# A change to a kernel

A Trainium2 kernel in Tile for eight cores. Each change is traced through the code before it is run; then its result is given, and at the end why.

## The inputs

From the reference program:

~~~python
D_MODEL = 1024
BATCH = 1
SEQ = 256
DEPTH = 1
CHUNK = 64
Q_BLOCK = 128
EPS = 1e-6
N_HEADS = 16
N_KV_HEADS = 4
HEAD_DIM = 64
ROPE_DIM = HEAD_DIM // 4
ROPE_THETA = 500000.0
IDX_HEADS = 8
IDX_DIM = 64
TOPK_MAX = 256
SSD_D_INNER = 2 * D_MODEL
SSD_HEAD_DIM = 64
SSD_HEADS = SSD_D_INNER // SSD_HEAD_DIM
SSD_GROUPS = 4
SSD_STATE = 128
SSD_CONV = 4
SSD_XBC = SSD_D_INNER + 2 * SSD_GROUPS * SSD_STATE
N_EXPERT_GROUPS = 4
EXPERTS_PER_GROUP = 8
EXPERT_TOPK = 2
EXPERT_HIDDEN = 256
Q_W = N_HEADS * HEAD_DIM
KV_W = N_KV_HEADS * HEAD_DIM
IQ_W = IDX_HEADS * IDX_DIM
SPLITS = (Q_W, KV_W, KV_W, IQ_W, IDX_DIM, IDX_HEADS, SSD_D_INNER, SSD_XBC, SSD_HEADS, D_MODEL, D_MODEL)
IN_PROJ_W = sum(SPLITS)
kernel_name = "hybrid_dsa_ssd_hiermoe_block"
~~~

The reference program's inputs, by name, type and shape, before any split over the cores:

~~~text
x: bfloat16 [1, 256, 1024]
attn_norm: bfloat16 [1, 1024]
w_in: bfloat16 [1, 1024, 9320]
q_norm: bfloat16 [1, 64]
k_norm: bfloat16 [1, 64]
idx_k_norm: bfloat16 [1, 64]
conv_w: bfloat16 [1, 4, 3072]
conv_b: bfloat16 [1, 3072]
dt_bias: bfloat16 [1, 32]
a_log: bfloat16 [1, 32]
d_skip: bfloat16 [1, 32]
ssd_norm: bfloat16 [1, 2048]
w_attn_branch: bfloat16 [1, 1024, 1024]
w_ssd_branch: bfloat16 [1, 2048, 1024]
w_out: bfloat16 [1, 1024, 1024]
ffn_norm: bfloat16 [1, 1024]
w_route_group: bfloat16 [1, 1024, 4]
b_route_group: bfloat16 [1, 4]
w_route_expert: bfloat16 [1, 1024, 32]
b_route_expert: bfloat16 [1, 32]
w_gate: bfloat16 [1, 4, 8, 1024, 256]
w_up: bfloat16 [1, 4, 8, 1024, 256]
w_down: bfloat16 [1, 4, 8, 256, 1024]
~~~

## The kernel

This version passes the check below. Parts that the changes do not touch are left out, as marked.

~~~python
import numpy as np
import concourse.bass as bass
from concourse import mybir
from concourse.kernels.custom_comms import mesh
F32 = mybir.dt.float32
BF = mybir.dt.bfloat16
ACT = mybir.ActivationFunctionType
ALU = mybir.AluOpType
AX = mybir.AxisListType
G = [list(range(8))]
C8 = ("core_a", "core_b", "hbm")
NEG = -1.0e30
EPS = 1e-6
CAP = 80
def input_shard_spec():
    return {
        "w_attn_branch": (None, C8, None),
        "w_ssd_branch": (None, C8, None),
        "w_gate": (None, ("core_a", "core_b"), "hbm", None, None),
        "w_up": (None, ("core_a", "core_b"), "hbm", None, None),
        "w_down": (None, ("core_a", "core_b"), "hbm", None, None),
    }
def _tables():
    half = 8
    inv = np.float32(500000.0) ** (-np.arange(half, dtype=np.float32) * np.float32(2.0) / np.float32(16))
    ang = np.arange(256, dtype=np.float32)[:, None] * inv[None, :].astype(np.float32)
    c, s = np.cos(ang.astype(np.float64)), np.sin(ang.astype(np.float64))
# ... lines 28 to 63 left out
    cs4 = np.stack([np.tile(cos_[:, own], (1, 1, 4)) for cos_ in (cos2, sin2)], 2)
# ... lines 65 to 71 left out
    return tab, adm8, cs4.reshape(128, 4096).astype(np.float32), tabb, pair.astype(np.float32), np.tile(np.arange(1, 257), (128, 1))
def kernel(tc, ins, outs):
    nc = tc.nc
    V, S, P, T, Q = nc.vector, nc.scalar, nc.gpsimd, nc.tensor, nc.sync
# ... lines 76 to 89 left out
    with tc.sbuf_pool(name="sb", bufs=1) as sb, tc.sbuf_pool(name="sp_", bufs=12) as sp_, tc.sbuf_pool(name="lp_", bufs=4) as lp_, tc.psum_pool(name="pp", bufs=8) as pp:
        def st(name, shape, dt=F32, tag=None):
            return sb.tile(shape, dt, name=name, tag=tag or name)
        def tm(name, shape, dt=F32):
            n = int(np.prod(shape[1:])) * (4 if dt == F32 else 2)
            assert n <= 2048
            return (lp_ if n > 1024 else sp_).tile(shape, dt, name=name, tag="x")
        def ps(name, dt=F32):
            return pp.tile([128, 512 if dt == F32 else 1024], dt, name=name, tag="b")
# ... lines 99 to 105 left out
        S.dma_start(out=gAb[:], in_=ins["attn_norm"][0].rearrange("(k p) -> p k", p=128))
        S.dma_start(out=tabb[:, 0:128], in_=tabb_d[:, 0:128])
        wi = ins["w_in"][0].rearrange("(k p) n -> p k n", p=128)
        def wload(name, off, n, tag=None):
            w = st(name, [128, 8, n], BF, tag=tag)
            Q.dma_start(out=w[:], in_=wi[:, :, bass.ds(off, n)])
            return w
        gB1 = st("gB1", [128, 3, 64], BF)
        S.dma_start(out=gB1[:, 0, :], in_=ins["idx_k_norm"][:, :].to_broadcast([128, 64]))
# ... lines 115 to 171 left out
        wgu = st("wgu", [128, 4, 2, 8, 256], BF)
        wg = [wgu[:, e, 0] for e in range(4)]
        wu = [wgu[:, e, 1] for e in range(4)]
        def loads0():
            V.memset(wgu[:, :, :, 0, 0:1], 0.0)
            V.memset(wdA[:, 0:2, 0, 0:1], 0.0)
            Q.dma_start(out=rb[:, 0:4], in_=ins["b_route_group"][:, :].to_broadcast([32, 4]))
            Q.dma_start(out=rb[:, 4:36], in_=ins["b_route_expert"][:, :].to_broadcast([32, 32]))
            Q.dma_start(out=wrb[:, :, 0:4], in_=ins["w_route_group"][0].rearrange("(k p) n -> p k n", p=128))
            Q.dma_start(out=wrb[:, :, 4:36], in_=ins["w_route_expert"][0].rearrange("(k p) n -> p k n", p=128))
            for e in range(4):
                for w, nm in ((wg[e], "w_gate"), (wu[e], "w_up")):
                    Q.dma_start(out=w, in_=ins[nm][0, 0, e].rearrange("(k p) n -> p k n", p=128))
            load_d(0)
            load_d(1)
        def load_d(e):
            Q.dma_start(out=wd[e], in_=ins["w_down"][0, 0, e].rearrange("(k p) n -> p k n", p=128))
        def loads1():
            P.memset(wdA[:, 2:4, 0, 0:1], 0.0)
            load_d(2)
            load_d(3)
        def last_trigger():
            return next(i for i in reversed(nc.cur_bb.bb.instructions) if "RemoteDMABroadcast" in type(i).__name__)
        o = 0
        def tb(n):
            nonlocal o
            a = tab[:, o:o + n]; o += n
            return a
        ident, perm, c16, s16, u0, sel, mske, msko = [tb(n) for n in (128, 128, 32, 32, 256, 32, 8, 8)]
        tri = u0[:, 0:128]
        identb, neg2 = tabb[:, 0:128], tabb[:, 128:384]
        sel3 = tabb[0:96, 384:896]
        slt = tabb[:, 896:960]
# ... lines 205 to 212 left out
        def rpow(o_, i_, shape_ap):
            P.tensor_tensor(o_, i_, shape_ap, ALU.pow)
        ET = mybir.EngineType
        def projT(name, lhs):
            p_ = ps(name)
            for k in range(8):
                for hl in range(2):
                    T.matmul(p_[:, 0:256], lhsT=lhs(k), rhs=xhl[:, k, hl, :], start=(k == 0 and hl == 0), stop=(k == 7 and hl == 1))
            return p_
        def projN(p_, t, n, w):
            for k in range(8):
                for hl in range(2):
                    T.matmul(p_[:, 0:n], lhsT=xhl[:, k, hl, t * 128:(t + 1) * 128], rhs=w(k), start=(k == 0 and hl == 0), stop=(k == 7 and hl == 1))
# ... lines 226 to 233 left out
        RS = st("RS", [128, 256])
        cc = c16.rearrange("p (t d) -> p t d", t=2)
        sn = s16.rearrange("p (t d) -> p t d", t=2)
        with tc.manual_schedule(engines={ET.PE, ET.Activation, ET.DVE}):
            V.tensor_copy(gA[:], gAb[:])
            for k2 in range(4):
                tp = ps("tp", BF)
                for kk in range(2):
                    for t in range(2):
                        k = 2 * k2 + kk
                        T.transpose(tp[:, kk * 256 + t * 128:kk * 256 + (t + 1) * 128], xt[:, t, k * 128:(k + 1) * 128], identb)
                for kk in range(2):
                    k = 2 * k2 + kk
                    S.activation(xhl[:, k, 0, :], tp[:, kk * 256:(kk + 1) * 256], ACT.Copy, scale=gA[:, k:k + 1])
                for kk in range(2):
                    k = 2 * k2 + kk
# ... lines 250 to 257 left out
            for t in range(2):
                S.activation(junk[:], xt[:, t, :], ACT.Square, accum_out=ss[:, t:t + 1])
                S.activation(A1[:, t, :], pi[t][:, 0:76], ACT.Copy)
            V.tensor_scalar(ms[:], ss[:], 1.0 / 1024, EPS, op0=ALU.mult, op1=ALU.add)
            V.tensor_scalar(es[:], ms[:], EPS, None, op0=ALU.mult)
# ... lines 263 to 280 left out
            S.activation(hs1[:], hs1[:], ACT.Exp, scale=-0.5)
            S.activation(iqs[:], iqp[:, 0:128], ACT.Copy)
            gBi = st("gBi", [128, 64])
            V.tensor_copy(gBi[:], gB1[:, 0, :])
# ... lines 285 to 304 left out
            V.tensor_tensor(iqT[:], iqt1[:], iqt2[:], ALU.add)
            S.activation(RS[:], rsp[:, 0:256], ACT.Copy)
            pB = projT("xp", lambda k: w_B[:, k, :])
            ikT = st("ikT", [128, 256])
            tq = ps("tq")
            for t in range(2):
                for b in range(2):
                    T.matmul(tq[b * 64:(b + 1) * 64, t * 128:(t + 1) * 128], lhsT=A1[:, t, 0:64], rhs=ident, start=True, stop=True)
            S.activation(ikT[:], tq[:, 0:256], ACT.Copy)
            vp2 = ps("vp2", BF)
            for i in range(4):
                T.transpose(vp2[:, 16 * i:16 * i + 5], rw[:, i * 128:(i + 1) * 128], identb[0:5, 0:5])
            vvc = st("vvc", [128, 4, 5])
            iws = st("iws", [128, 2])
# ... lines 319 to 334 left out
            def cv0(i, p_):
                if p_ is None:
                    V.tensor_tensor(xc[:, i, 3:259], xc[:, i, 3:259], RS[:], ALU.mult)
                else:
                    V.tensor_tensor(xc[:, i, 3:259], p_[:, 0:256], RS[:], ALU.mult)
                acc[i] = tm(f"acc{i}", [128, 256])
                S.activation(acc[i][:], xc[:, i, 0:256], ACT.Identity, scale=vvc[:, i, 0:1], bias=vvc[:, i, 4:5])
            def cvj(i, j):
                V.scalar_tensor_tensor(acc[i][:], xc[:, i, j:j + 256], vvc[:, i, j:j + 1], acc[i][:], op0=ALU.mult, op1=ALU.add)
            def cvt(i):
                th = tm(f"th{i}", [128, 256])
                S.activation(th[:], acc[i][:], ACT.Tanh, scale=0.5)
                return th
            def cvs(i, th):
                V.scalar_tensor_tensor(sc[:, i, :], th[:], 1.0, acc[i][:], op0=ALU.add, op1=ALU.mult)
# ... lines 350 to 366 left out
            pC = ps("xp")
            def cproj(ks):
                for k in ks:
                    for hl in range(2):
                        T.matmul(pC[:, 0:256], lhsT=w_C[:, k, :], rhs=xhl[:, k, hl, :], start=(k == 0 and hl == 0), stop=(k == 7 and hl == 1))
# ... lines 372 to 384 left out
            def rnd(n=1):
                for _ in range(n):
                    V.max(m8[:], wk[:])
                    V.match_replace(wk[:], m8[:], wk[:], -3.0e38)
# ... lines 389 to 414 left out
            A = st("A", [128, 2, 3, 64], tag="A")
            VP = st("VP", [128, 2, 2, 128])
            P.memset(VP[:], 0.0)
            for t in range(2):
                S.activation(A[:, t].rearrange("p h d -> p (h d)"), pq[t][:, 0:192], ACT.Copy)
            sq = tm("sq", [128, 2, 3, 64])
            P.tensor_tensor(sq[:], A[:], A[:], ALU.mult)
            for t in range(2):
                for hh in range(2):
                    S.activation(VP[:, t, hh, hh * 64:hh * 64 + 64], pq[t][:, 192:256], ACT.Copy, scale=rstd[:, t:t + 1])
            S.activation(ar[:], att[0:4, 0:256], ACT.Copy)
            V.max(m8[:], wk[:])
            cvj(3, 1)
# ... lines 428 to 438 left out
            for i in range(2):
                S.activation(xc[:, i, 3:259], px[i][:, 0:256], ACT.Copy)
            V.max(m8[:], wk[:])
            cvs(3, th3)
# ... lines 443 to 445 left out
            MB = st("MB", [128, 2, 256], BF)
# ... lines 447 to 476 left out
        with tc.manual_schedule(engines={ET.PE}):
            vp3 = ps("vp3", BF)
            T.transpose(vp3[:, 0:10], vec[:], identb[0:10, 0:10])
            vv = st("vv", [128, 10])
            V.tensor_copy(vv[:], vp3[:, 0:10])
# ... lines 482 to 484 left out
            for k in range(8):
                T.transpose(op_[:, k * 32:(k + 1) * 32], xo[:, k * 128:(k + 1) * 128], identb[0:32, 0:32])
            S.activation(xoT[:].rearrange("p k q -> p (k q)"), op_[:, 0:256], ACT.Copy)
            zs = st("zs", [128, 2, 256], tag="junk")
            for i in range(2):
# ... lines 490 to 503 left out
            V.tensor_copy(hT[:, 0:2, :].rearrange("p h n -> p (h n)"), tq2[0:64, :])
            S.activation(hT[:, 2, :], tk2[0:64, 0:256], ACT.Copy)
            yap = ps("yap")
            nm_ = st("nm_", [128, 2, 2]); sm_ = st("sm_", [128, 2, 2]); rc_ = st("rc_", [128, 2, 2])
            lps, pes = [], []
            for t in range(2):
                n = 128 * (t + 1)
                lp = ps("lp")
                T.matmul(lp[:, 0:2 * n], lhsT=identb, rhs=MB[:, t, 0:n].unsqueeze(1).to_broadcast([128, 2, n]), start=True, stop=False)
                for h in range(2):
                    T.matmul(lp[:, h * n:(h + 1) * n], lhsT=hT[:, h, t * 128:(t + 1) * 128], rhs=hT[:, 2, 0:n], start=False, stop=h == 1)
                lps.append(lp)
            for t in range(2):
                n = 128 * (t + 1)
                lv = lps[t][:, 0:2 * n].rearrange("p (h n) -> p h n", h=2)
                V.reduce_max(nm_[:, t, :], lv, axis=AX.X)
                V.tensor_scalar(nm_[:, t, :], nm_[:, t, :], -1.0, None, op0=ALU.mult)
                pe = tm(f"pe{t}", [128, 2, n])
                for h in range(2):
                    S.activation(pe[:, h, :], lv[:, h, :], ACT.Exp, bias=nm_[:, t, h:h + 1], accum_out=sm_[:, t, h:h + 1])
                V.reciprocal(rc_[:, t, :], sm_[:, t, :])
                for h in range(2):
                    V.tensor_scalar(pe[:, h, :], pe[:, h, :], rc_[:, t, h:h + 1], None, op0=ALU.mult)
                pes.append(pe)
            Gs = st("Gs", [128, 384])
            gp = ps("gp")
            T.matmul(gp[:, 0:256], lhsT=sc[:, 2, 0:128], rhs=sc[:, 3, :], start=True, stop=True)
            gp2 = ps("gp2")
            T.matmul(gp2[:, 0:128], lhsT=sc[:, 2, 128:256], rhs=sc[:, 3, 128:256], start=True, stop=True)
            S.activation(Gs[:, 0:256], gp[:, 0:256], ACT.Copy, scale=0.25)
            S.activation(Gs[:, 256:384], gp2[:, 0:128], ACT.Copy, scale=0.25)
            Xd = st("Xd", [128, 2, 256], tag="xo")
            for t in range(2):
                xtp = ps("xtp")
                for i in range(2):
                    T.transpose(xtp[:, i * 128:(i + 1) * 128], sc[:, i, t * 128:(t + 1) * 128], ident)
                V.tensor_tensor(Xd[:, t, :].rearrange("p (h d) -> p h d", h=4), xtp[:, 0:256].rearrange("p (h d) -> p h d", h=4), dth[:, t, :].unsqueeze(2).to_broadcast([128, 4, 64]), ALU.mult)
            Dc = st("Dc", [128, 2])
            V.tensor_scalar(Dc[0:64, :], hvf[0:64, 2, 0::2], 0.5, None, op0=ALU.mult)
            V.tensor_scalar(Dc[64:128, :], hvf[64:128, 2, 1::2], 0.5, None, op0=ALU.mult)
            dec4 = st("dec4", [128, 4, 384], tag="xo4")
            for h in range(4):
                bp = ps("bp")
                T.matmul(bp[:, 0:256], lhsT=sel3[:, h * 128:(h + 1) * 128], rhs=a3[:], start=True, stop=False)
                T.matmul(bp[:, 256:384], lhsT=sel3[:, h * 128:(h + 1) * 128], rhs=a3[:, 128:256], start=False, stop=False)
                T.matmul(bp[:, 0:128], lhsT=identb, rhs=neg2[:, 0:128], start=False, stop=False)
                T.matmul(bp[:, 256:384], lhsT=identb, rhs=neg2[:, 0:128], start=False, stop=True)
                S.activation(dec4[:, h, 0:256], bp[:, 0:256], ACT.Exp, bias=nac[:, 0, h:h + 1])
                S.activation(dec4[:, h, 256:384], bp[:, 256:384], ACT.Exp, bias=nac[:, 1, h:h + 1])
            gsx = st("gsx", [128, 2, 8, 32])
            GT = st("GT", [128, 2, 8, 32])
            def gate(a):
                gz = tm(f"gz{a}", [128, 256])
                V.tensor_tensor(gz[:], gpp[:, 0:256], RS[:], ALU.mult)
                S.activation(gsx[:, a].rearrange("p s (t q) -> p t s q", t=2), gz[:].rearrange("p (t s q) -> p t s q", t=2, s=8), ACT.Tanh, scale=0.5)
                mesh.tile_mesh_alltoall_device(tc, GT[:, a], gsx[:, a], "R p S f -> S p R f", replica_groups=G, stream=f"g{a}")
            gpp = ps("gpp")
            pTs = []
            for h in range(2):
                for k in range(4 * h, 4 * h + 4):
                    for hl in range(2):
                        T.matmul(gpp[:, 0:256], lhsT=w_g[:, k, 0, :], rhs=xhl[:, k, hl, :], start=(k == 0 and hl == 0), stop=(k == 7 and hl == 1))
                pt = ps("pt")
                T.transpose(pt[:, 0:128], pes[0][:, h, :], ident)
                T.transpose(pt[:, 128:256], pes[1][:, h, 0:128], ident)
                T.transpose(pt[:, 256:384], pes[1][:, h, 128:256], ident)
                pT = tm(f"pT{h}", [128, 384])
                if h:
                    S.activation(pT[:], pt[:, 0:384], ACT.Copy)
                else:
                    V.tensor_copy(pT[:], pt[:, 0:384])
                pTs.append(pT)
            yS = st("yS", [128, 2, 2, 256], BF)
            ysq = st("ysq", [128, 2, 256], tag="rel")
            def ypart(i):
                yp = ps("yp")
                for h2 in range(2):
                    h = 2 * i + h2
                    dec = dec4[:, h, :]
                    (P if h >= 2 else V).tensor_tensor(dec, dec, Gs[:], ALU.mult)
                    oo = yp[h2 * 64:(h2 + 1) * 64, :]
                    T.matmul(oo[:, 0:256], lhsT=Xd[:, 0, h * 64:(h + 1) * 64], rhs=dec[:, 0:256], start=True, stop=False)
                    T.matmul(oo[:, 128:256], lhsT=Xd[:, 1, h * 64:(h + 1) * 64], rhs=dec[:, 256:384], start=False, stop=True)
                ya_ = tm(f"ya{i}", [128, 256])
                V.scalar_tensor_tensor(ya_[:], sc[:, i, :], Dc[:, i:i + 1], yp[:, 0:256], op0=ALU.mult, op1=ALU.add)
                V.tensor_tensor(ya_[:], ya_[:], zs[:, i, :], ALU.mult)
                S.activation(yS[:, i, 0, :], ya_[:], ACT.Copy, scale=gS[:, i:i + 1])
                P.tensor_tensor(ysq[:, i, :], ya_[:], ya_[:], ALU.mult)
                V.scalar_tensor_tensor(yS[:, i, 1, :], ya_[:], gS[:, i:i + 1], yS[:, i, 0, :], op0=ALU.mult, op1=ALU.subtract)
            ypart(0)
            for h in range(2):
                pT = pTs[h]
                T.matmul(yap[:, 0:256], lhsT=VP[:, 0, h, :], rhs=pT[:, 0:256], start=h == 0, stop=False)
                T.matmul(yap[:, 128:256], lhsT=VP[:, 1, h, :], rhs=pT[:, 256:384], start=False, stop=h == 1)
            yA = st("yA", [128, 2, 256], BF)
            S.activation(yA[:, 0, :], yap[:, 0:256], ACT.Copy)
            V.tensor_tensor(yA[:, 1, :], yap[:, 0:256], yA[:, 0, :], ALU.subtract)
        PR = st("PR", [128, 2, 2, 2, 2, 512], BF, tag="big")
        pw = [[st("pw00", [128, 2, 2, 512], BF, tag="xc"), st("pw01", [128, 2, 2, 512], BF, tag="w_x")],
              [st("pw10", [128, 2, 2, 512], BF, tag="w_z"), st("pw11", [128, 2, 2, 512], BF, tag="xt")]]
        sso = st("sso", [128, 2])
        SSo = st("SSo", [128, 2])
        rk = st("rk", [128, 2])
        sS = st("sS", [128, 2, 2, 16], BF)
        wrf = st("wrf", [128, 8, 36])
        sel16 = slt[:, 0:16]
        m1 = st("m1", [128, 8, 32])
        MG = st("MG", [128, 8, 2, 32], BF)
        mm = st("mm", [128, 8, 32])
        x1 = st("x1", [128, 8, 32])
        h16 = st("h16", [128, 8, 32], BF)
        HT = st("HT", [128, 2, 8, 128], BF, tag="xo4")
        sq1 = tm("sq1", [128, 8, 32])
        hg = tm("hg", [128, 8, 32])
        def partial(b, hf, lhs, w, n, mid=None):
            for t in range(2):
                pp_ = ps("pp_")
                for j in range(n):
                    for hl in range(2):
                        T.matmul(pp_[:], lhsT=lhs(j, hl)[:, t * 128:(t + 1) * 128], rhs=w(j)[:, hf * 512:(hf + 1) * 512], start=(j == 0 and hl == 0), stop=(j == n - 1 and hl == 1))
                d_ = pw[b][hf][:, t]
                S.activation(d_[:, 0, :], pp_[:], ACT.Copy)
                V.tensor_tensor(d_[:, 1, :], pp_[:], d_[:, 0, :], ALU.subtract)
                if t == 0 and mid is not None:
                    mid()
            mesh.tile_mesh_alltoall_device(tc, PR[:, b, hf].rearrange("p t a n -> p (t a n)"), pw[b][hf][:].rearrange("p t a n -> p (t a n)"), "R (S q) f -> S (R q) f", replica_groups=G, stream=f"p{b}{hf}")
        def core_sum(b, hf):
            mp_ = ps("mp_")
            for d in range(4):
                for t in range(2):
                    terms = [(0, sS[:, t, 0, :]), (1, sS[:, t, 0, :]), (0, sS[:, t, 1, :])] if b else [(0, sel16), (1, sel16)]
                    for n, (hl, r_) in enumerate(terms):
                        T.matmul(mp_[:, d * 32 + t * 16:d * 32 + t * 16 + 16], lhsT=PR[:, b, hf, t, hl, d * 128:(d + 1) * 128], rhs=r_, start=n == 0, stop=n == len(terms) - 1)
            dd = slice(hf * 4, hf * 4 + 4)
            mv = mp_[:, 0:128].rearrange("p (d q) -> p d q", d=4)
            V.scalar_tensor_tensor((mm if b else m1)[:, dd, :], GT[:, b, dd, :], 1.0, mv, op0=ALU.add, op1=ALU.mult)
            if b:
                V.tensor_tensor(mm[:, dd, :], mm[:, dd, :], m1[:, dd, :], ALU.add)
                S.activation(MG[:, dd, 0, :], mm[:, dd, :], ACT.Copy)
                V.tensor_tensor(MG[:, dd, 1, :], mm[:, dd, :], MG[:, dd, 0, :], ALU.subtract)
        def warm(n):
            wp = ps("wp")
            for k in range(n):
                T.matmul(wp[:, 0:256], lhsT=xhl[:, 0, 0, 0:128], rhs=xhl[:, 0, 0, :], start=k == 0, stop=k == n - 1)
        rman = tc.manual_schedule(engines={ET.PE, ET.Activation, ET.DVE})
        rman.__enter__()
        if True:
            ypart(1)
            fa = (lambda j, hl: yA[:, hl, :], lambda j: wa, 1)
            fs_ = (lambda j, hl: yS[:, j, hl, :], lambda j: ws[:, j, :], 2)
            partial(0, 0, *fa)
            partial(0, 1, *fa)
            sspp = ps("sspp")
            for t in range(2):
                for i in range(2):
                    T.matmul(sspp[:, t:t + 1], lhsT=ysq[:, i, t * 128:(t + 1) * 128], rhs=ones[:, 0:1], start=i == 0, stop=i == 1)
            V.tensor_copy(sso[:], sspp[:, 0:2])
            mesh.tile_mesh_alltoall_device(tc, SSo[:], sso[:], "R (S q) f -> S (R q) f", replica_groups=G, stream="q")
            partial(1, 0, *fs_)
            gate(0)
            rkp = ps("rkp")
            def rkm():
                T.matmul(rkp[:, 0:2], lhsT=pair[:], rhs=SSo[:], start=True, stop=True)
                V.tensor_scalar(rk[:], rkp[:, 0:2], 1.0 / 512, 4 * EPS, op0=ALU.mult, op1=ALU.add)
                rpow(rk[:], rk[:], mhalf[:, 0:2])
            partial(1, 1, *fs_)
            rkm()
            for t in range(2):
                V.tensor_scalar(sS[:, t, 0, :], sel16, rk[:, t:t + 1], None, op0=ALU.mult)
            for t in range(2):
                V.scalar_tensor_tensor(sS[:, t, 1, :], sel16, rk[:, t:t + 1], sS[:, t, 0, :], op0=ALU.mult, op1=ALU.subtract)
            gpp = projT("gpp", lambda k: w_g[:, k, 1, :])
            gate(1)
            with tc.issue_after(last_trigger()):
                loads1()
            S.activation(wrf[:], wrb[:], ACT.Copy)
            trib = st("trib", [128, 128], BF)
            S.activation(trib[:], tri, ACT.Copy)
            core_sum(0, 0)
            core_sum(0, 1)
            warm(8)
            core_sum(1, 0)
            warm(4)
            core_sum(1, 1)
            xps = [ps("xp1") for _ in range(2)]
            for rh in range(2):
                for dh in range(2):
                    for d in range(4):
                        for R in range(4 * rh, 4 * rh + 4):
                            T.matmul(xps[dh][:, d * 64:(d + 1) * 64], lhsT=wo[:, R, (4 * dh + d) * 128:(4 * dh + d + 1) * 128], rhs=MG[:, R].rearrange("p a q -> p (a q)"), start=(R == 0 and d == 0), stop=(R == 7 and d == 3))
            for dh in range(2):
                dd = slice(4 * dh, 4 * dh + 4)
                xv = xps[dh][:, 0:256].rearrange("p (d a q) -> p d a q", d=4, a=2)
                V.scalar_tensor_tensor(x1[:, dd, :], xv[:, :, 0, :], 0.5, xoT[:, dd, :], op0=ALU.mult, op1=ALU.add)
                V.scalar_tensor_tensor(x1[:, dd, :], xv[:, :, 1, :], 0.5, x1[:, dd, :], op0=ALU.mult, op1=ALU.add)
                V.tensor_tensor(h16[:, dd, :], x1[:, dd, :], gF[:, dd].unsqueeze(2).to_broadcast([128, 4, 32]), ALU.mult)
                mesh.tile_mesh_allgather_device(tc, HT[:, dh], h16[:, dd, :].rearrange("p d q -> p (d q)"), "R p f -> S p R f", replica_groups=G, stream=f"h{dh}")
                S.activation(sq1[:, dd, :], x1[:, dd, :], ACT.Square)
            V.tensor_tensor(hg[:], x1[:], gF.unsqueeze(2).to_broadcast([128, 8, 32]), ALU.mult)
            warm(4)
            htp = ps("htp", BF)
            for d in range(8):
                if d == 4:
                    warm(4)
                T.transpose(htp[0:32, d * 128:(d + 1) * 128], h16[:, d, :], identb)
            htk = st("htk", [32, 1024], BF)
            S.activation(htk[:], htp[0:32, :], ACT.Copy)
            np_ = ps("np_")
            for d in range(8):
                T.matmul(np_[0:32, 0:1], lhsT=sq1[:, d, :], rhs=ones[:, 0:1], start=d == 0, stop=d == 7)
            r1 = st("r1", [32, 1])
            V.tensor_scalar(r1[:], np_[0:32, 0:1], 1.0 / 1024, EPS, op0=ALU.mult, op1=ALU.add)
            rpow(r1[:], r1[:], mhalf[0:32, 0:1])
            rp = ps("rp")
            for d in range(8):
                T.matmul(rp[0:32, 0:36], lhsT=hg[:, d, :], rhs=wrf[:, d, :], start=d == 0, stop=d == 7)
            rd = st("rd", [32, 32])
            V.tensor_scalar(rd[:], ident[0:32, 0:32], r1[:], None, op0=ALU.mult)
            ap0 = ps("ap_")
            for k in range(4):
                T.matmul(ap0[:, 0:256], lhsT=wg[0][:, k, 0:128], rhs=HT[:, 0, :, k * 32:(k + 1) * 32], start=k == 0, stop=False)
            rpb = ps("rpb")
            T.matmul(rpb[:, 0:32], lhsT=ones[0:32, :], rhs=rd[:], start=True, stop=True)
            r1f = st("r1f", [128, 32])
            S.activation(r1f[:], rpb[:, 0:32], ACT.Copy)
        R1 = st("R1", [128, 8, 32], tag="RS")
        mesh.tile_mesh_allgather_device(tc, R1[:], r1f[:], "R p f -> S p R f", replica_groups=G, stream="r")
        lg = st("lg", [32, 36])
        V.scalar_tensor_tensor(lg[:], rp[0:32, 0:36], r1[:], rb[:], op0=ALU.mult, op1=ALU.add)
        gm = st("gm", [32, 4])
        V.reduce_max(gm[:, 0:1], lg[:, 0:4], axis=AX.X)
        V.tensor_scalar(gm[:, 1:2], gm[:, 0:1], -1.0, None, op0=ALU.mult)
        ge = st("ge", [32, 4])
        S.activation(ge[:], lg[:, 0:4], ACT.Exp, bias=gm[:, 1:2], accum_out=gm[:, 2:3])
        goh = st("goh", [32, 4])
        V.tensor_scalar(goh[:], lg[:, 0:4], gm[:, 0:1], NEG, op0=ALU.is_lt, op1=ALU.mult)
        el = st("el", [32, 32])
        V.tensor_tensor(el[:].rearrange("p (g e) -> p g e", g=4), lg[:, 4:36].rearrange("p (g e) -> p g e", g=4), goh[:].unsqueeze(2).to_broadcast([32, 4, 8]), ALU.add)
        t8 = st("t8", [32, 8])
        V.max(t8[:], el[:])
        sm = st("sm", [32, 33], BF)
        V.tensor_copy(sm[:, 32:33], r1[:])
        V.tensor_scalar(sm[:, 0:32], el[:], t8[:, 1:2], None, op0=ALU.is_ge)
        SEL = st("SEL", [128, 2, 33], BF)
        with tc.issue_after(last_trigger()):
          mesh.tile_mesh_allgather_device(tc, SEL[:], sm[:], "R (t p) k -> S (R p) t k", sizes={"t": 2}, replica_groups=G, stream="m")
        HTK = st("HTK", [128, 2, 1024], BF, tag="w_g")
        with tc.issue_after(last_trigger()):
            mesh.tile_mesh_allgather_device(tc, HTK[:], htk[:], "R (t p) k -> S (R p) t k", sizes={"t": 2}, replica_groups=G, stream="t")
        nv = st("nv", [32, 4])
        V.tensor_scalar(nv[:, 0:1], t8[:, 0:1], -1.0, None, op0=ALU.mult)
        S.activation(nv[:, 1:2], t8[:, 1:2], ACT.Exp, bias=nv[:, 0:1])
        V.tensor_scalar(nv[:, 1:2], nv[:, 1:2], 1.0, gm[:, 2:3], op0=ALU.add, op1=ALU.mult)
        V.reciprocal(nv[:, 2:3], nv[:, 1:2])
        V.tensor_scalar(nv[:, 2:3], nv[:, 2:3], 0.5, None, op0=ALU.mult)
        ex = st("ex", [32, 32])
        S.activation(ex[:], el[:], ACT.Exp, bias=nv[:, 0:1])
        cm = st("cm", [32, 32])
        V.scalar_tensor_tensor(cm[:], el[:], t8[:, 1:2], ex[:], op0=ALU.is_ge, op1=ALU.mult)
        cwt = st("cwt", [32, 33])
        V.tensor_scalar(cwt[:, 0:32], cm[:], nv[:, 2:3], None, op0=ALU.mult)
        V.tensor_copy(cwt[:, 32:33], r1[:])
        CW = st("CW", [128, 2, 33])
        mesh.tile_mesh_allgather_device(tc, CW[:], cwt[:], "R (t p) k -> S (R p) t k", sizes={"t": 2}, replica_groups=G, stream="w")
        mkf = st("mkf", [128, 2])
        mkr = st("mkr", [128, 2])
        pos = st("pos", [128, 3])
        cnt = st("cnt", [1, 1], mybir.dt.int32)
        ye0 = st("ye0", [128, 2, 1024], BF, tag="ws")
        p01 = st("p01", [128, 2, CAP], BF)
        p1r = st("p1r", [128, 2, CAP], BF)
        ptT = st("ptT", [128, 2, 128], BF)
        dcb = st("dcb", [128, 2, 512], BF, tag="w_B")
        a0 = st("a0", [128, 2, 256], BF)
        R1f = R1[:].rearrange("p r q -> p (r q)")
        def gate_up(e, f, first=None):
            pr = []
            for w in (wg[e], wu[e]):
                ap_ = first or ps("ap_")
                ks = range(4, 8) if first else range(8)
                first = None
                for k in ks:
                    T.matmul(ap_[:, 0:256], lhsT=w[:, k, f * 128:(f + 1) * 128], rhs=HT[:, k // 4, :, (k % 4) * 32:(k % 4 + 1) * 32], start=k == 0, stop=k == 7)
                pr.append(ap_)
            return pr
        def tok(ap):
            return ap.rearrange("p (r t q) -> p r t q", r=8, t=2)
        def act_a(pr, e, f):
            gg = tm(f"eg{e}{f}", [128, 256])
            V.tensor_tensor(gg[:], pr[0][:, 0:256], R1f, ALU.mult)
            th = tm(f"eth{e}{f}", [128, 256])
            S.activation(th[:], gg[:], ACT.Tanh, scale=0.5)
            return gg, th
        def act_b(gg, th, pr, a, f):
            V.scalar_tensor_tensor(th[:], th[:], 1.0, gg[:], op0=ALU.add, op1=ALU.mult)
            V.tensor_tensor(a[:, f, :].rearrange("p (t r q) -> p r t q", t=2, r=8), tok(th[:]), tok(pr[1][:, 0:256]), ALU.mult)
        def down(e, a, t, hf):
            dn_ = ps("dn")
            for f in range(2):
                T.matmul(dn_[:], lhsT=a[:, f, t * 128:(t + 1) * 128], rhs=wd[e][:, f, hf * 512:(hf + 1) * 512], start=f == 0, stop=f == 1)
            return dn_
        def weights(sfx):
            cwo = st(f"cwo{sfx}", [128, 2, 4])
            V.tensor_copy(cwo[:], CW[:, :, bass.ds(pidv * 4, 4)])
            cwr = st(f"cwr{sfx}", [128, 2, 4])
            V.tensor_tensor(cwr[:], cwo[:], CW[:, :, 32:33].to_broadcast([128, 2, 4]), ALU.mult)
            return cwo, cwr
        pr0 = gate_up(0, 0, ap0)
        pr1 = gate_up(0, 1)
        a00 = act_a(pr0, 0, 0)
        V.reduce_max(mkb[:, 2:4], SEL[:, :, bass.ds(pidv * 4 + 1, 3)], axis=AX.X)
        warm(8)
        pc = ps("pc")
        T.matmul(pc[:, 0:3], lhsT=trib[:], rhs=mkb[:, 2:5], start=True, stop=False)
        T.matmul(pc[:, 0:3], lhsT=onesb[:], rhs=mkb[:, 1:4], start=False, stop=False)
        T.matmul(pc[:, 0:3], lhsT=onesb[:], rhs=mkb[:, 0:3], start=False, stop=True)
        a01 = act_a(pr1, 0, 1)
        V.tensor_tensor(mkr[:], mkb[:, 2:4], SEL[:, :, 32], ALU.mult)
        V.tensor_copy(cnt[:], pc[0:1, 2:3])
        V.tensor_copy(pos[:], pc[:, 0:3])
        act_b(*a00, pr0, a0, 0)
        for t in range(2):
            V.tensor_scalar(p1r[:, t, :], iob[:, 0:CAP], pos[:, t:t + 1], mkr[:, t:t + 1], op0=ALU.is_equal, op1=ALU.mult)
        act_b(*a01, pr1, a0, 1)
        V.tensor_copy(mkf[:], mkb[:, 2:4])
        warm(8)
        rman.__exit__(None, None, None)
        ENG = (ET.PE, ET.Activation, ET.DVE)
        cv = nc.values_load(cnt[0:1, 0:1], engines=ENG, min_val=0, max_val=256)
        po = [st("po0", [128, 2, 512], BF, tag="xc"), st("po1", [128, 2, 512], BF, tag="w_x")]
        PO = [st("PO0", [128, 2, 512], BF, tag="w_z"), st("PO1", [128, 2, 512], BF, tag="xt")]
        with tc.If(cv > CAP) as cmp_:
            _, cwr = weights("o")
            yacc = st("yacc", [128, 2, 1024], tag="xhl")
            for e in range(4):
                if e:
                    a = st("aov", [128, 2, 256], BF)
                    for f in range(2):
                        pr = gate_up(e, f)
                        act_b(*act_a(pr, e, f), pr, a, f)
                else:
                    a = a0
                for t in range(2):
                    for hf in range(2):
                        hs = slice(hf * 512, (hf + 1) * 512)
                        dn_ = down(e, a, t, hf)
                        if e == 0:
                            V.tensor_scalar(yacc[:, t, hs], dn_[:], cwr[:, t, e:e + 1], None, op0=ALU.mult)
                        else:
                            V.scalar_tensor_tensor((po[hf][:, t, :] if e == 3 else yacc[:, t, hs]), dn_[:], cwr[:, t, e:e + 1], yacc[:, t, hs], op0=ALU.mult, op1=ALU.add)
        with cmp_.Else():
            with tc.manual_schedule(engines={ET.PE, ET.Activation, ET.DVE}):
                hs_ = st("hs_", [128, 8, CAP], BF, tag="wa")
                for kh in range(2):
                    g_ = ps("g_")
                    for k in range(4):
                        for t in range(2):
                            T.matmul(g_[:, k * CAP:(k + 1) * CAP], lhsT=HTK[:, t, (4 * kh + k) * 128:(4 * kh + k + 1) * 128], rhs=p1r[:, t, :], start=t == 0, stop=t == 1)
                    o_ = hs_[:, 4 * kh:4 * kh + 4, :].rearrange("p k n -> p (k n)")
                    if kh:
                        V.tensor_copy(o_, g_[:, 0:4 * CAP])
                    else:
                        S.activation(o_, g_[:, 0:4 * CAP], ACT.Copy)
                cwo, cwr = weights("m")
                cwb = st("cwb", [128, 2, 4], BF)
                V.tensor_copy(cwb[:], cwo[:])
                for t in range(2):
                    V.tensor_scalar(p01[:, t, :], iob[:, 0:CAP], pos[:, t:t + 1], mkf[:, t:t + 1], op0=ALU.is_equal, op1=ALU.mult)
                for t in range(2):
                    for hf in range(2):
                        hs = slice(hf * 512, (hf + 1) * 512)
                        dn_ = down(0, a0, t, hf)
                        if hf:
                            V.tensor_scalar(ye0[:, t, hs], dn_[:], cwr[:, t, 0:1], None, op0=ALU.mult)
                        else:
                            S.activation(ye0[:, t, hs], dn_[:], ACT.Copy, scale=cwr[:, t, 0:1])
                dc = []
                def inject(hf):
                    for t in range(2):
                        scs[t, hf] = ps("sc_")
                        T.matmul(scs[t, hf][:], lhsT=identb, rhs=ye0[:, t, hf * 512:(hf + 1) * 512], start=True, stop=False)
                cws = st("cws", [128, 3, CAP], tag="w_C")
                acts = {}
                for e in range(1, 5):
                    if e < 4:
                        u_ = ps("u_")
                        for f in range(2):
                            for gi, w in enumerate((wg[e], wu[e])):
                                c0 = (2 * f + gi) * CAP
                                for k in range(8):
                                    T.matmul(u_[:, c0:c0 + CAP], lhsT=w[:, k, f * 128:(f + 1) * 128], rhs=hs_[:, k, :], start=k == 0, stop=k == 7)
                        if e == 1:
                            c_ = ps("c_")
                            for j in range(3):
                                for t in range(2):
                                    T.matmul(c_[:, j * CAP:(j + 1) * CAP], lhsT=cwb[:, t, j + 1:j + 2].to_broadcast([128, 128]), rhs=p01[:, t, :], start=t == 0, stop=t == 1)
                            tp_ = ps("tp_", BF)
                            for t in range(2):
                                T.transpose(tp_[0:CAP, t * 128:(t + 1) * 128], p01[:, t, :], identb)
                            S.activation(cws[:].rearrange("p e n -> p (e n)"), c_[:, 0:3 * CAP], ACT.Copy)
                            for i in range(2):
                                dc.append(ps("dc"))
                        uv = u_[:, 0:4 * CAP].rearrange("p (f g n) -> p f g n", f=2, g=2)
                        th = tm(f"ct{e}", [128, 2, CAP])
                        S.activation(th[:], uv[:, :, 0, :], ACT.Tanh, scale=0.5)
                        V.scalar_tensor_tensor(th[:], th[:], 1.0, uv[:, :, 0, :], op0=ALU.add, op1=ALU.mult)
                        V.tensor_tensor(th[:], th[:], uv[:, :, 1, :], ALU.mult)
                        a = st(f"ac{e}", [128, 2, CAP], BF)
                        V.tensor_tensor(a[:], th[:], cws[:, e - 1, :].unsqueeze(1).to_broadcast([128, 2, CAP]), ALU.mult)
                        acts[e] = a
                        if e == 2:
                            S.activation(ptT[0:CAP].rearrange("p t n -> p (t n)"), tp_[0:CAP, 0:256], ACT.Copy)
                    if e == 4:
                        scs = {}
                        inject(0)
                    if e > 1:
                        for hf in range(2):
                            for f in range(2):
                                T.matmul(dc[hf][0:CAP, :], lhsT=acts[e - 1][:, f, :], rhs=wd[e - 1][:, f, hf * 512:(hf + 1) * 512], start=e == 2 and f == 0, stop=e == 4 and f == 1)
                inject(1)
                S.activation(dcb[0:CAP, 0, :], dc[0][0:CAP, :], ACT.Copy)
                V.tensor_copy(dcb[0:CAP, 1, :], dc[1][0:CAP, :])
                for hf in range(2):
                    for t in range(2):
                        T.matmul(scs[t, hf][:], lhsT=ptT[0:CAP, t, :], rhs=dcb[0:CAP, hf, :], start=False, stop=True)
                    S.activation(po[hf][:, 0, :], scs[0, hf][:], ACT.Copy)
                    V.tensor_copy(po[hf][:, 1, :], scs[1, hf][:])
        with tc.manual_schedule(engines={ET.PE, ET.Activation, ET.DVE}):
            for hf in range(2):
                mesh.tile_mesh_alltoall_device(tc, PO[hf][:].rearrange("p t n -> p (t n)"), po[hf][:].rearrange("p t n -> p (t n)"), "R (S q) f -> S (R q) f", replica_groups=G, stream=f"o{hf}")
            fo = st("fo", [32, 1024], BF)
            fps = []
            for hf in range(2):
                fp = ps("fp")
                for d in range(4):
                    T.matmul(fp[0:32, d * 128:(d + 1) * 128], lhsT=x1[:, hf * 4 + d, :], rhs=ident, start=d == 0, stop=False)
                fps.append(fp)
            FO = st("FO", [32, 2, 8, 512], BF, tag="big")
            ov = out.rearrange("(t r q) n -> t q r n", t=2, r=8)
            for hf in range(2):
                fp = fps[hf]
                for t in range(2):
                    T.matmul(fp[0:32, :], lhsT=slt[:, t * 32:(t + 1) * 32], rhs=PO[hf][:, t, :], start=False, stop=t == 1)
                hs = slice(hf * 512, (hf + 1) * 512)
                if hf:
                    S.activation(fo[:, hs], fp[0:32, :], ACT.Copy)
                else:
                    V.tensor_copy(fo[:, hs], fp[0:32, :])
                mesh.tile_mesh_allgather_device(tc, FO[:, hf], fo[:, hs], "R p f -> S p R f", replica_groups=G, stream=f"f{hf}")
                for t in range(2):
                    Q.dma_start(out=ov[t][:, :, hs], in_=FO[t * 16:(t + 1) * 16, hf])
~~~

## The check

Each version is built for the chip and then run in the instruction-level simulator with its race detector on. The run must end, and the outputs must be finite and agree with the reference within bounds. A version can fail by a data race, a semaphore race, a deadlock, NaN or inf, wrong values, a read of memory that it has not written, or a refusal by the build. The simulator fills memory that was never written with NaN and refuses most reads of bytes that still belong to an earlier tile. Tile gives a tile its slot at its first write; tiles of one tag take their slots in the order in which the code first writes them, while other ready work may be reordered; a deadlock over slots is found when the kernel is built.

## Change 1, to the kernel above

~~~diff
--- before.py
+++ after.py
@@ -701,13 +701,6 @@
                 S.activation(sq1[:, dd, :], x1[:, dd, :], ACT.Square)
             V.tensor_tensor(hg[:], x1[:], gF.unsqueeze(2).to_broadcast([128, 8, 32]), ALU.mult)
             warm(4)
-            htp = ps("htp", BF)
-            for d in range(8):
-                if d == 4:
-                    warm(4)
-                T.transpose(htp[0:32, d * 128:(d + 1) * 128], h16[:, d, :], identb)
-            htk = st("htk", [32, 1024], BF)
-            S.activation(htk[:], htp[0:32, :], ACT.Copy)
             np_ = ps("np_")
             for d in range(8):
                 T.matmul(np_[0:32, 0:1], lhsT=sq1[:, d, :], rhs=ones[:, 0:1], start=d == 0, stop=d == 7)
@@ -717,6 +710,11 @@
             rp = ps("rp")
             for d in range(8):
                 T.matmul(rp[0:32, 0:36], lhsT=hg[:, d, :], rhs=wrf[:, d, :], start=d == 0, stop=d == 7)
+            htp = ps("htp", BF)
+            for d in range(8):
+                T.transpose(htp[0:32, d * 128:(d + 1) * 128], h16[:, d, :], identb)
+            htk = st("htk", [32, 1024], BF)
+            S.activation(htk[:], htp[0:32, :], ACT.Copy)
             rd = st("rd", [32, 32])
             V.tensor_scalar(rd[:], ident[0:32, 0:32], r1[:], None, op0=ALU.mult)
             ap0 = ps("ap_")
@@ -809,24 +807,29 @@
             V.tensor_tensor(cwr[:], cwo[:], CW[:, :, 32:33].to_broadcast([128, 2, 4]), ALU.mult)
             return cwo, cwr
         pr0 = gate_up(0, 0, ap0)
-        pr1 = gate_up(0, 1)
         a00 = act_a(pr0, 0, 0)
         V.reduce_max(mkb[:, 2:4], SEL[:, :, bass.ds(pidv * 4 + 1, 3)], axis=AX.X)
-        warm(8)
+        pr1 = [ps("ap_") for _ in range(2)]
+        def half(i, ks):
+            for k in ks:
+                T.matmul(pr1[i][:, 0:256], lhsT=(wg, wu)[i][0][:, k, 128:256], rhs=HT[:, k // 4, :, (k % 4) * 32:(k % 4 + 1) * 32], start=k == 0, stop=k == 7)
+        half(0, range(8))
+        half(1, range(4))
         pc = ps("pc")
         T.matmul(pc[:, 0:3], lhsT=trib[:], rhs=mkb[:, 2:5], start=True, stop=False)
         T.matmul(pc[:, 0:3], lhsT=onesb[:], rhs=mkb[:, 1:4], start=False, stop=False)
         T.matmul(pc[:, 0:3], lhsT=onesb[:], rhs=mkb[:, 0:3], start=False, stop=True)
         a01 = act_a(pr1, 0, 1)
         V.tensor_tensor(mkr[:], mkb[:, 2:4], SEL[:, :, 32], ALU.mult)
+        half(1, range(4, 8))
         V.tensor_copy(cnt[:], pc[0:1, 2:3])
         V.tensor_copy(pos[:], pc[:, 0:3])
-        act_b(*a00, pr0, a0, 0)
         for t in range(2):
             V.tensor_scalar(p1r[:, t, :], iob[:, 0:CAP], pos[:, t:t + 1], mkr[:, t:t + 1], op0=ALU.is_equal, op1=ALU.mult)
+        act_b(*a00, pr0, a0, 0)
         act_b(*a01, pr1, a0, 1)
         V.tensor_copy(mkf[:], mkb[:, 2:4])
-        warm(8)
+        warm(4)
         rman.__exit__(None, None, None)
         ENG = (ET.PE, ET.Activation, ET.DVE)
         cv = nc.values_load(cnt[0:1, 0:1], engines=ENG, min_val=0, max_val=256)
~~~

### Trace

1. Hunks in diff order.
 a. The block `htp`/`htk` (eight transposes, an inner `warm(4)`, one ACT copy) leaves its place before `np_`.
 b. The same block, without that `warm(4)`, returns after the `rp` matmuls and before `rd`. PSUM tag `b`; `h16`, `identb`, `htk`.
 c. `pr1 = gate_up(0, 1)` and a `warm(8)` go. Two tiles `ap_` and a helper `half(i, ks)` come after the `mkb` reduction; `half(0, range(8))`, `half(1, range(4))` stand before `pc`.
 d. `half(1, range(4, 8))` stands after `act_a(pr1, 0, 1)` and `mkr`.
 e. `act_b(*a00, ...)` moves behind the two `p1r` writes.
 f. The closing `warm(8)` becomes `warm(4)`.

2. Hunk a/b, data. Does anything read `htk` or `htp` before the new place? Between old and new place stand `np_`, `r1`, `rpow` and `rp`. They read `sq1`, `ones`, `hg` and `wrf`. The first reader of `htk` is `mesh.tile_mesh_allgather_device(tc, HTK[:], htk[:], ...)`, well after. The transposes read `h16[:, d, :]`, written for both halves in the `dh` loop. `htp` is BF with 1024 columns, 2048 bytes, one bank; d=0 fills columns 0:128, d=3 384:512, d=7 896:1024. Each run is 128 two-byte elements on a 4-byte boundary, the form in which the Trainium skill's PSUM page says every transposed element lands at its own address. Transposes clear the bank's bits, but nothing accumulates in `htp`, and `rp` and `np_` have banks of their own.

3. Hunk b, engine order. PE, ACT and DVE keep program order here. PE now runs `np_`(8), `rp`(8), `htp`(8), `ap0`(4), `rpb`. ACT runs the `sq1` squares, `htk`, `r1f`. Could ACT's `htk` wait on something behind `r1f`? It waits on the transposes, which follow `rp`, which needs `hg` (DVE, earlier) and `wrf` (ACT, earlier). `r1f` waits on `rpb`, whose `rd` needs `r1` from DVE and the Pool `pow`; none of these needs `htk`. No circle. The HTK broadcast is held behind the SEL trigger by `issue_after(last_trigger())`; both still follow `htk` in the code, and `htk` needs nothing remote, so no core waits for a peer to form it. The triggers and their order are untouched.

4. PSUM slots. Tag `b` has 8. First-write order after the change: xp1 a, xp1 b, wp, np_, rp, htp, ap0, rpb (8), then the up tile of `gate_up(0, 0, ap0)` (9), pr1[0] (10), pr1[1] (11), pc (12), wp (13). Tile 9 needs one of the first eight back: xp1 a was read by the `x1` operations, before any of these. Tiles 10 and 11 can use xp1 b and the unread wp. Tile 12 can use np_, read by `V.tensor_scalar(r1[:], np_...)`. Tile 13 can use rp, read by `lg`, earlier on DVE than every changed DVE line. htp goes back with `htk`, and rpb with `r1f`. At the peak, up0, pr1[0], pr1[1], pc and wp are held, with ap0 at most one more: six of 8. No wait for a slot points forward.

5. Hunk c, the sums. Does `half` compute what `gate_up(0, 1)` did? There w is `wg[0]` or `wu[0]`, f=1, so lhsT is `w[:, k, 128:256]`. `(wg, wu)[i][0][:, k, 128:256]` gives the same AP. rhs for k=0 is `HT[:, 0, :, 0:32]`, for k=3 `HT[:, 0, :, 96:128]`, for k=4 `HT[:, 1, :, 0:32]`, for k=7 `HT[:, 1, :, 96:128]`; 8×32 = 256 columns. i=0: start at k=0, stop at k=7. i=1: start at k=0, none for 1..3, then 4..6, stop at k=7. Every k is added once.

6. Is the split group i=1 damaged by `pc`, whose first matmul has `start=True` between its halves? By the PSUM page of the Trainium skill, `first_mm` clears bits over the bank that holds the output. pr1[1] is live until `act_b(*a01, ...)`, so `pc` has another slot, hence another bank. `half(1, range(4, 8))` finds the bits set by k=0..3 and adds. It is finished without an intervening reset in its bank.

7. Does a reader see a half-built sum? `act_a` reads only `pr[0][:, 0:256]`, so `a01` reads pr1[0], completed by `half(0, range(8))`. The line that reads pr1[1] is `tok(pr[1][:, 0:256])` in `act_b(*a01, pr1, a0, 1)`, which stands after `half(1, range(4, 8))`; the tile dependency puts a wait on the k=7 matmul. DVE reading pr1[0] while PE writes pr1[1] touches different banks, so no collision.

8. PE/DVE crossing. PE: up0, half 0, first half 1, pc, last half 1, warm. DVE: gg00, `mkb` reduction, gg01, mkr, cnt, pos, p1r ×2, act_b 00, act_b 01, mkf. pc waits for the reduction, which waits for gg00 (ap0, k=7, before pc on PE, plus R1) and SEL. gg01 waits for half 0, before pc. `cnt` waits for pc. act_b 01 waits for the last half 1, which has nothing of DVE's in front except pc's inputs. ACT's two Tanh wait for gg00 and gg01 in that order. All edges go forward.

9. Hunk e. `p1r` needs `pos`, `mkr` and `iob`; `pos` and `mkr` precede it. `act_b(*a00)` needs eth00, eg00 and pr0[1], all still live. Pool `sp_` takes eg00, eth00, eg01, eth01 in the old order, 1024 bytes each, so n > 1024 is false. All four are formed before either `act_b` in both versions, so the later release holds no extra slot. `a0` halves f=0 and f=1 are written before `down`, in either branch.

10. Hunk f and the removed warms. `warm` writes a `wp` that nobody reads, and reads `xhl` only; no wait, semaphore or result hangs on its count. k runs 0..3 with start at 0 and stop at 3. `yacc` reuses tag `xhl` afterwards, tracked against warm's reads.

11. New names: `half` is a local function; its namesake in `_tables` is another scope. `pr1` is bound before `half` is called. No SBUF tile is added.

12. Weighing: no step yields a fault. The riskiest new access is the DVE read of pr1[1], whose group is split around `pc`; it is closed by `half(1, range(4, 8))` standing before `act_b(*a01, pr1, a0, 1)` and by pr1[1] and pc holding separate banks. The forecast is a pass.

Verdict before the run: it passes the check (chance of passing: 93 in 100).

### Result

The version passed the check.

## Why change 1 passed

A near version read memory that it had not written, or went out of bounds:

~~~text
concourse.bass_interp.WorkerFailure: Worker process crashed during simulation: 1 (exit code 1), 2 (exit code 1), 3 (exit code 1), 4 (exit code 1), 5 (exit code 1), 6 (exit code 1), 7 (exit code 1), 8 (exit code 1)
Worker 1 raised RuntimeError: Attempt to read data for psum tensor htp_1269 (id: 68) accessed memory that's potentially conflicting with
- pp__953 (line 98, id: 51)
- mp__1064 (line 98, id: 58)
~~~

From that version to this one:

~~~diff
--- before.py
+++ after.py
@@ -713,6 +713,5 @@
             htp = ps("htp", BF)
             for d in range(8):
-                if d == 4:
-                        T.transpose(htp[0:32, d * 128:(d + 1) * 128], h16[:, d, :], identb)
+                T.transpose(htp[0:32, d * 128:(d + 1) * 128], h16[:, d, :], identb)
             htk = st("htk", [32, 1024], BF)
             S.activation(htk[:], htp[0:32, :], ACT.Copy)
~~~

The transpose block moved behind `rp` is the likeliest place to break, because one ACT read takes the whole tile: `S.activation(htk[:], htp[0:32, :], ACT.Copy)`. In this version `T.transpose(htp[0:32, d * 128:(d + 1) * 128], h16[:, d, :], identb)` stands directly under `for d in range(8):`. Eight slices of 128 columns fill all 1024 on partitions 0:32, so every byte read is `htp`'s own.

The near version put the transpose under `if d == 4:`. Only columns 512:640 were written, and the copy still read 0:1024. The other 896 columns held what earlier users of that slot had left. The message says so: `htp_1269` conflicts with `pp__953` and `mp__1064`, tiles of `partial` and `core_sum` under the same PSUM tag `b`. The deciding rule, that most reads of bytes still belonging to an earlier tile are refused, comes from the check's text, and the message shows that this copy's read is one of them.

The rest holds by the code. `act_a(pr1, 0, 1)` reads only `pr[0]`, finished by `half(0, range(8))`. `half(1, range(4, 8))` closes the second sum before `act_b(*a01, pr1, a0, 1)` reads it. `pc` has its own bank, so its `start=True` cannot clear that sum's bits, by the zero-region rule of the Trainium skill's PSUM page.

The trace in hindsight. The forecast was right. Step 2 decided it for the moved block: it ran d=0, 3 and 7 of the eight slices, which together cover columns 0:1024 before the copy, and that cover is what the near version lost. Steps 5 to 7 closed the split sum. Step 3 has one false sentence: "`htk` needs nothing remote, so no core waits for a peer to form it". `htk` comes from `h16`, from `x1`, from `xps`, from `MG`, and `MG` from `PR` and `GT`, which the earlier alltoalls fill from peers. The step's conclusion stands, since those exchanges are earlier and unchanged. The pass settles the slot question of step 4 for the build; it settles nothing about a chip.

To carry over. When a loop that fills a PSUM tile is moved or loses a guarded line, check that the slices still written cover every column of the later full-width read, since an unwritten part of a reused slot still belongs to an earlier tile.
